# A change to a kernel

A Trainium2 kernel in raw Bass. Each change is traced through the code before it is run; then its result is given, and at the end why.

## The inputs

From the reference program:

~~~python
D_MODEL = 1024
BATCH = 1
SEQ = 256
DEPTH = 1
MEM_LEN = 256
HEAD_DIM = 64
N_HEADS = D_MODEL // HEAD_DIM
N_KV_GROUPS = 4
HEADS_PER_GROUP = N_HEADS // N_KV_GROUPS
CMP_BLOCK = 32
CMP_STRIDE = 16
SEL_BLOCK = 64
SEL_TOP_N = 16
WINDOW = 512
Q_BLOCK = 128
SEL_Q_CHUNK = 16
CONV_CH = D_MODEL
CONV_WIDTH = 31
X_HEADS = 4
X_HEAD_DIM = D_MODEL // X_HEADS
D_FF = int(math.ceil(8 * D_MODEL / 3 / 256)) * 256
REL_BUCKETS = 32
REL_MAX_DIST = 128
EPS = 1e-6
SPLIT_SIZES = (
    2 * CONV_CH,
    N_HEADS * HEAD_DIM,
    N_KV_GROUPS * HEAD_DIM,
    N_KV_GROUPS * HEAD_DIM,
    N_KV_GROUPS * HEAD_DIM,
    N_KV_GROUPS * HEAD_DIM,
    N_KV_GROUPS * HEAD_DIM,
    N_KV_GROUPS * HEAD_DIM,
    3 * N_HEADS,
    D_MODEL,
    D_MODEL,
)
N_IN = sum(SPLIT_SIZES)
SPLIT_POINTS = tuple(int(v) for v in np.cumsum(SPLIT_SIZES)[:-1])
D_MIX = D_MODEL
D_A = D_MIX // 2
D_B = D_MIX - D_A
A_GROUPS = 8
A_GROUP_DIM = D_A // A_GROUPS
CHUNK = 128
B_HEADS = 8
N_KEYS = 128
def setup_inputs(seed=0):
    out = dict(first_inputs(seed))
    for name, value in second_inputs(seed + 1).items():
        if name != "x":
            out[name + "_2"] = value
    return out
def setup_inputs(seed=0):
    import zlib
    import numpy as np
    out = dict(_drawn_inputs(seed))
    spreads = {}
    factors = {'norm_mix_g': 3.104,
     'conv_ln_g': 2.726,
     'norm_x_g': 6.649,
     'ln_v_g_2': 10.55,
     'ln_v_b_2': 9.861,
     'b_spatial_2': 10.412,
     'out_norm_a_g_2': 10.774,
     'out_norm_b_g_2': 10.305,
     'norm2_g_2': 9.936,
     'final_norm_g_2': 8.178,
     'conv_dw_b': 3.234,
     'conv_ln_b': 4.726,
     'norm_ffn_g': 4.305}
    for name, (base, spread) in spreads.items():
        noise = np.random.default_rng([zlib.crc32(name.encode()), seed]).standard_normal(out[name].shape)
        drawn = base * np.exp(spread * noise) if base else spread * noise
        out[name] = __import__('jax').numpy.asarray(drawn.astype(out[name].dtype))
    for name, factor in factors.items():
        out[name] = (out[name] * factor).astype(out[name].dtype)
    return out
~~~

## The kernel

This version passes the check below. Parts that the changes do not touch are left out, as marked.

~~~python
from contextlib import ExitStack
import math
import numpy as np
import concourse.bass as bass
from concourse import mybir
F32 = mybir.dt.float32
F32R = mybir.dt.float32r
U32 = mybir.dt.uint32
ALU = mybir.AluOpType
ACT = mybir.ActivationFunctionType
AX = mybir.AxisListType.X
# ... lines 12 to 18 stand in the diff
EPS = 1e-6
NEG = -1e30
MAX_FLOOR = -1e29
G, R, HD = 4, 4, 64
NH = G * R
CONV_W = 31
CMP_BLOCK, CMP_STRIDE = 32, 16
NCMP = (S - CMP_BLOCK) // CMP_STRIDE + 1
XH, XHD = 4, 256
FC = 22
H2, HD2 = 8, 64
PH, TOPK, NK = 8, 16, 128
NEXP = 128
EARLY = NEXP // 2
TB = 4
BLOCKS = S // TB
STAGES = [("xk", 8), ("xv", 8), ("kc", 2), ("vc", 2), ("uconv", 16), ("q", 8), ("ks", 2), ("kw", 2), ("gates", 1), ("v", 4),
          ("gattn", 8), ("gconv", 8), ("pwout", 16), ("xq", 8), ("xo", 8),
          ("ffn", 3 * FC), ("va", 4), ("q2", 4), ("k2", 4), ("ua", 4), ("v2", 4), ("wout2", 8),
          ("wq2", 2 * PH), ("expert_u", NEXP), ("expert_v", NEXP)]
FIRST, UNITS = {}, 0
HEADS_ALONE = (5, 10, 15)
GATE_UNITS = 16 - len(HEADS_ALONE)
PWOUT = [(0, 0), (0, 1), (0, 2), (1, 0), (0, 3), (1, 1), (0, 4), (1, 2), (0, 5), (1, 3), (0, 6), (1, 4), (0, 7), (1, 5), (1, 6), (1, 7)]
for _name, _n in STAGES:
# ... lines 44 to 46 left out
def build(nc, stream, xT_d, memT_d, cols_d, dw_d, onehot_d, relb_d, pos_d, w1_d, w2_d, ident_d, iota_d,
          lnv_d, rope_d, wsT_d, bs_d, lc_d, skT_d, fg_d, out_d):
    ctx = ExitStack()
    with ctx:
        def sb(name, shape, dt=F32):
            return ctx.enter_context(nc.sbuf_tensor(name, shape, dt))
        def sem(name):
            return ctx.enter_context(nc.semaphore(name))
# ... lines 55 to 91 left out
        bias = at(17408, NH, 384)
# ... lines 93 to 100 left out
        cmid = at(32040, 2, G * NCMP)
        posterm = at(32160, 2)
        kcmp = at(32164, 2 * NCMP)
        gates = at(32194, 3, NH, TT)
# ... lines 105 to 109 left out
        onehot = at(6144, 512)
        relb = at(6656, NH)
        brow = at(6688, 512)
# ... lines 113 to 129 left out
        rinv8 = at(13480, 8, 2)
        qq = at(16384, 2 * PH, S)
        eq = at(16384, P, TOPK)
        prod = at(18432, PH, TOPK, TOPK)
        sc = at(20480, TT, 2 * PH, NK)
        cand = at(20480, TT * PH, TOPK, TOPK)
        rest = at(24576, 256)
        val = at(24832, TT, PH, 2, TOPK)
        idx = at(25344, TT, PH, 2, TOPK).bitcast(U32)
        idxf = at(25856, TT, PH, 2, TOPK)
        cval = at(26368, TT * PH, TOPK)
        cidx = at(26624, TT * PH, TOPK).bitcast(U32)
        cpart = at(26880, 2, TT * PH * TOPK).bitcast(U32)
        cpartf = at(27392, 2, TT * PH * TOPK)
        pick = at(27904, 3, TT, PH * TOPK)
        psm = at(28672, TT * PH)
        iota = at(28688, P)
        skT = at(28816, 2, P)
        iota_k = sb("iota_k", [P, P])
        wall = at(0, P, S)
        act_hot = act2[:].rearrange("p a (b i) -> p (a b) i", i=NEXP)
        std_hot = std[:].rearrange("p (b i) -> p b i", i=NEXP)
        row_hot = [[act_hot[:, j, :] for j in range(TB)], [std_hot[:, 0, :], std_hot[:, 1, :], ident[:], ones[:]]]
        fin = at(0, TT, D)
# ... lines 154 to 160 stand in the diff
        unit_done = sem("unit_done")
        bank_free = [sem(f"bank_free{b}") for b in range(8)]
        act_seq, dve_seq, pool_seq = sem("act_seq"), sem("dve_seq"), sem("pool_seq")
        consts_in, const2_in, lnv_in = sem("consts_in"), sem("const2_in"), sem("lnv_in")
        x_in, mem_in = sem("x_in"), [sem("mem_first"), sem("mem_second")]
        onehot_in = sem("onehot_in")
        w1_in = sem("w1_in")
        init = sem("init")
        norm_sq = sem("norm_sq")
        col_sum = sem("col_sum")
        col_std = sem("col_std")
        silu_done = sem("silu_done")
        ffn_prod = sem("ffn_prod")
        norm_sum = sem("norm_sum")
        norm_out = sem("norm_out")
        opnd_hi = sem("opnd_hi")
        opnd_ready = sem("opnd_ready")
        brow_done = sem("brow_done")
        brow_sb = sem("brow_sb")
        brow_out = sem("brow_out")
        bias_in = sem("bias_in")
        z_in = [sem("kc_shifted"), sem("vc_shifted")]
        gate_sig = sem("gate_sig")
        cmp_h = sem("cmp_h")
        cmp_o = sem("cmp_o")
        taps = sem("taps")
        scores = sem("scores")
        biased = sem("biased")
        exped = sem("exped")
        scale_ready = sem("scale_ready")
        scaled = sem("scaled")
        probsT = sem("probsT")
        attended = sem("attended")
        conv_sum = sem("conv_sum")
        conv_cent = sem("conv_cent")
        conv_sq = sem("conv_sq")
        csum_done = sem("csum_done")
        csum_seq = sem("csum_seq")
        y_split = sem("y_split")
        wout_bank = sem("wout_bank")
        conv_var = sem("conv_var")
        conv_ln = sem("conv_ln")
        conv_act = sem("conv_act")
        y_ready = sem("y_ready")
        xs = sem("xs")
        xs_max = sem("xs_max")
        xs_rinv = sem("xs_rinv")
        xs_scaled = sem("xs_scaled")
# ... lines 209 to 245 left out
        U = FIRST
# ... lines 247 to 255 left out
        def pwout_unit(kind, n):
            return U["pwout"] + PWOUT.index((kind, n))
# ... lines 258 to 262 left out
        def _(sp):
            def load(u, slot, guarded):
                if guarded:
                    sp.wait_ge(lo_ready, u - RING + 1)
                src = stream[u] if isinstance(u, int) else stream[bass.ds(u, 1)].rearrange("a p n -> p (a n)")
# ... lines 268 to 285 left out
        def _(pe):
# ... lines 287 to 303 left out
            def project_cols(u, b, name=None, first=None):
# ... lines 305 to 313 left out
                m.then_inc(unit_done, 1)
# ... lines 315 to 319 left out
            def row_unit(u0, j, b, first=None):
# ... lines 321 to 333 left out
                m.then_inc(unit_done, 1)
# ... lines 335 to 358 left out
            take(2, "brow")
            pe.matmul(bank[2][0:NH, :], relb[0:32], onehot[0:32], start=True, stop=True).then_inc(brow_done, 1)
            pe.wait_ge(init, 2)
            norm(N_MIX)
            project_rows(U["xv"], 0, "xv0")
            project_rows(U["xv"] + 4, 2, "xv1")
            for name in ("kc", "vc", "uconv", "q", "ks", "kw"):
# ... lines 366 to 372 left out
            for l in range(CMP_BLOCK // 2):
                for kv in range(2):
                    m = pe.matmul(bank[kv][kv * HD:(kv + 1) * HD, 0:(G + 1) * NCMP], w1[:, kv, l, :],
                                  z[kv][:, :, 2 * l:2 * l + CMP_STRIDE * (NCMP - 1) + 1:CMP_STRIDE],
# ... lines 377 to 381 left out
            pe.matmul(bank[2][:, 0:G * NCMP], w2[0:HD, 0, :], cmid[0:HD, 0, :], start=True, stop=True).then_inc(cmp_o, 1)
            drained(1)
            take(3, "vcmp")
            for g in range(G):
                m = pe.matmul(bank[3][0:NCMP, g * HD:(g + 1) * HD], cmid[HD:P, 1, g * NCMP:(g + 1) * NCMP], w2[HD:P, 1, 0:HD],
# ... lines 387 to 392 left out
            def nsa_scores(pair):
# ... lines 394 to 401 left out
                for t in range(TT):
                    for hh in (2 * pair, 2 * pair + 1):
                        c, r, g, gp = head(hh)
                        m = pe.matmul(bank[2 * (hh % 2)][:, 384 + t * NCMP:384 + (t + 1) * NCMP], qT[r, c, t * P:(t + 1) * P],
                                      kcmp[r, gp * NCMP:(gp + 1) * NCMP], start=True, stop=True)
                        if t == TT - 1:
                            m.then_inc(scores, 1)
            def nsa_transposes(hh):
                s = hh % 2
                pe.wait_ge(scaled, hh + 1)
                for b in range(2):
# ... lines 413 to 417 left out
                    m = pe.transpose(bank[4 + b][0:NCMP, 384:512], prob[:, s, 768 + b * NCMP:768 + (b + 1) * NCMP], ident[:])
                m.then_inc(probsT, 1)
            def nsa_values(pair):
# ... lines 421 to 434 left out
                for hh in both:
                    c, r, g, gp = head(hh)
                    pe.matmul(o[r, 0:S], vcmp[0:NCMP, gp, r], pT[0:NCMP, hh % 2, :, 384:512], start=False, stop=True,
# ... lines 438 to 441 left out
            for t in range(TT):
                t0 = slice(t * P, (t + 1) * P)
                take(4 + t, ("gates", t))
                for c in range(KC):
                    n0 = slice(c * P, c * P + 3 * NH)
                    o, s = bank[4 + t][:, 0:3 * NH], u % RING
# ... lines 448 to 450 left out
            m.then_inc(unit_done, 1)
# ... lines 452 to 456 left out
            for pair in range(NH // 2):
                nsa_transposes(2 * pair)
                if pair + 1 < NH // 2:
# ... lines 460 to 475 left out
            def rows_out(u, n, xh, xl, name, landed_bank):
# ... lines 477 to 486 left out
                m.then_inc(unit_done, 1)
            for kind, n in PWOUT:
                u = pwout_unit(kind, n)
                if kind == 0:
# ... lines 491 to 556 left out
            def ffn_up(u, slot, b, free, first=None):
# ... lines 558 to 566 left out
                m.then_inc(unit_done, 1)
            def ffn_down(u, slot, f, par, first=False, last=False):
# ... lines 569 to 576 left out
                m.then_inc(unit_done, 1)
# ... lines 578 to 714 left out
            def expert_up(u, slot, b, free, first=None):
# ... lines 716 to 723 left out
                m.then_inc(unit_done, 1)
# ... lines 725 to 759 left out
            def expert_down(u, slot, n, par, last=False):
# ... lines 761 to 767 left out
                        pe.matmul(o, h_hi[:, par, t0], w_hi[:, slot, n0], start=False, stop=False, skip_group_check=True)
                        pe.matmul(o, h_hi[:, par, t0], w_lo[:, slot, n0], start=False, stop=False, skip_group_check=True)
                        m = pe.matmul(o, h_lo[:, par, t0], w_hi[:, slot, n0], start=False, stop=last, skip_group_check=True)
                    if last and t == 0:
                        m.then_inc(fin_bank, 1)
                m.then_inc(unit_done, 1)
            u0 = U["expert_v"]
            with pe.Fori(0, NEXP // RING - 1) as i:
                for k in range(RING):
                    expert_down(i * RING + (u0 + k), (u0 + k) % RING, i * RING + k, k % 2)
            for n in range(NEXP - RING, NEXP):
                expert_down(u0 + n, (u0 + n) % RING, n, n % 2, last=n == NEXP - 1)
        @block.gpsimd
        def _(pool):
            pool.wait_ge(mem_in[0], 16)
            pool.dma_start(xT, xT_d).then_inc(x_in, 16)
            pool.dma_start(onehot[0:32], onehot_d).then_inc(onehot_in, 16)
            pool.dma_start(relb[0:32], relb_d).then_inc(onehot_in, 16)
            pool.dma_start(cols[:, 0:10, :], cols_d).then_inc(consts_in, 16)
            pool.dma_start(ident[:], ident_d).then_inc(consts_in, 16)
            pool.dma_start(dw, dw_d).then_inc(consts_in, 16)
            pool.memset(ones[:], 1.0 / D).then_inc(init, 1)
            pool.memset(eps[:], EPS).then_inc(init, 1)
            pool.memset(vconv[:, :, 0:CONV_W - 1], 0.0).then_inc(init, 1)
            for kv in range(2):
# ... lines 793 to 807 stand in the diff
            pool.dma_start(w2[HD:P, 1, 0:HD], w2_d[1]).then_inc(w1_in, 16)
            for kv in range(2):
                pool.dma_start(z[kv][0:HD, G, 0:CMP_BLOCK], pos_d[kv]).then_inc(w1_in, 16)
                pool.dma_start(z[kv][HD:P, G, 0:CMP_BLOCK - 1], pos_d[kv][:, 1:CMP_BLOCK]).then_inc(w1_in, 16)
            for kv, (name, src) in enumerate((("kc", kcT), ("vc", vcT))):
                for j in range(2):
                    emptied(pool, (name, j))
                for odd in range(2):
# ... lines 816 to 823 stand in the diff
            for hh in range(NH):
                s = hh % 2
                pool.wait_ge(scale_ready, hh + 1)
                pool.wait_ge(exped, hh + 1)
                for b in range(3):
                    for t in range(TT):
                        n0, n1 = [(0, P), (P, 384)][t] if b < 2 else (t * NCMP, (t + 1) * NCMP)
# ... lines 831 to 836 stand in the diff
                        if pair == 0:
                            pool.tensor_tensor(csum, cacc[:, 0, :], cacc[:, 1, :], ALU.add).then_inc(csum_seq, 1)
                        else:
                            pool.wait_ge(csum_seq, 2 * pair - 1)
                            pool.tensor_tensor(csum, csum, cacc[:, 2 * pair, :], ALU.add).then_inc(csum_seq, 1)
                            pool.wait_ge(csum_seq, 2 * pair)
                            ins = pool.tensor_tensor(csum, csum, cacc[:, 2 * pair + 1, :], ALU.add)
                            ins.then_inc(csum_seq if pair < 3 else csum_done, 1)
            for h in range(XH):
                pool.wait_ge(xs_rinv, h + 1)
                emptied(pool, ("xs", h))
                for t in range(TT):
                    v = xprob[:, h % 2, t * S:(t + 1) * S]
                    ins = pool.tensor_scalar(v, v, rinv[:, h % 2, t:t + 1], 1.0, ALU.mult, ALU.mult)
                ins.then_inc(xs_scaled, 1)
            pool.wait_ge(norm_sum, 3)
            for dst, src in ((wsT, wsT_d), (rope, rope_d), (bs, bs_d), (lc, lc_d), (skT, skT_d), (iota, iota_d)):
                pool.dma_start(dst, src).then_inc(const2_in, 16)
            for n in range(2):
                pool.dma_start(lnv[:, n, :], lnv_d[n:n + 1, :].to_broadcast([P, 512])).then_inc(lnv_in, 16)
            for t in range(TT):
                emptied(pool, ("route", t))
            for n in range(BLOCKS):
                q = n % 2
                if n >= 2:
# ... lines 862 to 867 left out
            pool.dma_start(fg, fg_d.to_broadcast([P, D])).then_inc(fg_in, 16)
        @block.scalar
        def _(act):
            rounded, seq = [0], [0]
            def hi(u, slot):
                act.wait_ge(landed[slot], (u - slot) * (16 // RING) + 16)
                if not isinstance(u, int) or u >= RING:
                    act.wait_ge(unit_done, u - RING + 1)
                act.activation(w_hi[:, slot, :], raw[:, slot, :], ACT.Copy).then_inc(hi_ready, 1)
# ... lines 877 to 884 left out
            def from_unit(u):
                hi_to(u + RING)
                act.wait_ge(unit_done, u + 1)
            def copy_cols(name, n, dst, scale=1.0, func=ACT.Copy):
# ... lines 889 to 891 left out
            def copy_rows(name, first, dst, scale=1.0, func=ACT.Copy):
# ... lines 893 to 896 left out
            def norm(k, b=3):
                act.wait_ge(norm_sum, k + 1)
                act.activation(std[:], bank[b][:, 0:S], ACT.Sqrt, bias=eps[:, 0:1]).then_inc(bank_free[b], 1)
# ... lines 900 to 904 left out
                    emptied(act, (name, j))
                    squares(j)
            def scaled_operand(k, gain):
                operand(k, lambda c: xT[:, c, :], lambda c: None, scale=lambda c: cols[:, gain, c:c + 1])
            def operand(k, source, ready, first=0, scale=None):
                hi_to(FIRST_USE[k] + RING - 1)
                act.wait_ge(unit_done, FIRST_USE[k]) if FIRST_USE[k] else None
                for c in range(KC):
                    ready(c)
                    act.activation(a_hi[:, c, :], source(c), ACT.Copy, scale=1.0 if scale is None else scale(c))\
                       .then_inc(opnd_hi, 1)
            def normed_operand(k, n):
                operand(k, lambda c: hf[:, c, :], lambda c: act.wait_ge(norm_out, KC * n + c + 1))
            def row_std(v, n):
                act.wait_ge(stat_ready, n)
                act.activation(v, v, ACT.Sqrt, bias=eps[:, 0:1]).then_inc(stat_std, 1)
            for half in range(2):
                act.wait_ge(mem_in[half], 16)
                for c in range(half * KC // 2, (half + 1) * KC // 2):
                    act.activation(a_hi[:, c, :], hf[:, c, :], ACT.Copy).then_inc(opnd_hi, 1)
                hi_to(half + 1)
            hi_to(RING - 1)
            act.wait_ge(x_in, 16)
            act.activation(sq, xT, ACT.Square).then_inc(norm_sq, 1)
            for j in range(8):
                copy_cols("xk", j, kx[:, j, :])
            act.wait_ge(brow_done, 1)
            act.activation(brow[0:NH, 0:S], bank[2][0:NH, 0:S], ACT.Copy).then_inc(bank_free[2], 1)
            act.wait_ge(init, 2)
            norm(N_MIX)
            for half in range(2):
                copy_rows(f"xv{half}", U["xv"] + 4 * half, [vx[:, t, half * 512:(half + 1) * 512] for t in range(TT)])
            act.wait_ge(consts_in, 48)
            normed_operand(O_MIX, 0)
            for name, dst in (("kc", kcT), ("vc", vcT)):
                for j in range(2):
                    copy_cols(name, j, dst[:, j, :])
            for j in range(KC):
                from_unit(U["uconv"] + 2 * j + 1)
                if j >= 2:
                    emptied(act, ("uconv", 2 * (j - 2)))
                b, _ = filled[("uconv", 2 * j + 1)]
                act.activation(act2[:, j % 2, :], bank[b][:, 0:S], ACT.Sigmoid).then_inc(bank_free[b], 1)
            for j in range(8):
                copy_cols("q", j, qT[:, j, :], scale=HD ** -0.5)
            for name, dst in (("ks", ksT), ("kw", kwT)):
                for j in range(2):
                    copy_cols(name, j, dst[:, j, :])
            for kv in range(2):
                act.wait_ge(cmp_h, kv + 1)
                r = slice(kv * HD, (kv + 1) * HD)
                after(act.activation(posterm[r, kv:kv + 1], bank[kv][r, G * NCMP:G * NCMP + 1], ACT.Copy))
                act.activation(cmid[r, kv, :], bank[kv][r, 0:G * NCMP], ACT.Silu, bias=posterm[r, kv:kv + 1])\
                   .then_inc(bank_free[kv], 1)
            act.wait_ge(cmp_o, 1)
            for odd in range(2):
                r = slice(odd * HD, (odd + 1) * HD)
                k4 = bank[2][r, 0:G * NCMP].rearrange("p (a o n) -> p a o n", a=2, o=2)[:, :, odd, :]
                ins = act.activation(kcmp[r, :].rearrange("p (a n) -> p a n", a=2), k4, ACT.Copy)
            ins.then_inc(bank_free[2], 1)
            act.wait_ge(cmp_o, 2)
            act.activation(vcmp[0:NCMP], bank[3][0:NCMP, 0:2 * P].rearrange("p (a b) -> p a b", a=2), ACT.Copy)\
               .then_inc(bank_free[3], 1)
            def nsa_exp(hh):
                s = hh % 2
                act.wait_ge(biased, hh + 1)
                for b in range(3):
                    for t in range(TT):
                        n0, n1 = [(0, P), (P, 384)][t] if b < 2 else (t * NCMP, (t + 1) * NCMP)
                        v = prob[:, s, 384 * b + n0:384 * b + n1]
                        k = 2 * b + t
                        ins = act.activation(v, v, ACT.Exp, bias=mx[:, s, k:k + 1], accum_out=sums[:, s, k:k + 1])
                ins.then_inc(exped, 1)
            from_unit(U["gates"])
            for t in range(TT):
                b, _ = filled[("gates", t)]
                act.activation(gates[:, :, :, t], bank[b][:, 0:3 * NH].rearrange("p (b h) -> p b h", b=3), ACT.Sigmoid)\
# ... lines 982 to 986 left out
            def gate_copy(n, b=7):
                act.wait_ge(unit_done, U["gattn"] + n + 1)
                dst = gatt[:, n, :] if n < KC else gcon[:, n - KC, :]
                act.activation(dst, bank[b][:, 0:S], ACT.Copy).then_inc(bank_free[b], 1)
            def probs_out(hh):
# ... lines 992 to 995 left out
                for b in range(2):
                    act.activation(pT[:, s, b, :], bank[4 + b][:, :], ACT.Copy).then_inc(bank_free[4 + b], 1)
            for pair in range(NH // 2):
# ... lines 999 to 1004 left out
                if pair + 1 < NH // 2:
# ... lines 1006 to 1008 left out
                if pair + 1 < NH // 2:
# ... lines 1010 to 1025 left out
            act.activation(std[:], bank[1][:, 0:S], ACT.Sqrt, bias=eps[:, 0:1]).then_inc(bank_free[1], 1)
            for c in range(KC):
                act.wait_ge(conv_ln, c + 1)
                act.activation(sq[:, c, :], hf[:, c, :], ACT.Silu, bias=cols[:, CONV_LNB, c:c + 1]).then_inc(conv_act, 1)
# ... lines 1030 to 1035 left out
            for i, (kind, n) in enumerate(PWOUT):
                hi_to(U["pwout"] + i + RING)
                if kind == 1 and n + 2 < KC or i == 1 or i == 2:
                    k = n + 2 if kind == 1 else i - 1
                    act.wait_ge(y_ready, k + 1)
                    if k >= 2:
                        act.wait_ge(unit_done, pwout_unit(1, k - 2) + 1)
                    act.activation(h_hi[:, k % 2, :], hf[:, k, :], ACT.Copy).then_inc(opnd_hi, 1)
            def tail_operand(name, k, gain, released):
                act.wait_ge(unit_done, FIRST_USE[k] - 1)
                for c in range(KC):
                    emptied(act, (name, c // 2))
                    if c == released:
                        act.wait_ge(unit_done, FIRST_USE[k])
                    act.activation(a_hi[:, c, :], xT[:, c, :], ACT.Copy, scale=cols[:, gain, c:c + 1]).then_inc(opnd_hi, 1)
# ... lines 1051 to 1053 left out
            def x_exp(h):
# ... lines 1055 to 1058 left out
                for t in range(TT):
                    ins = act.activation(xprob[:, s, t * S:(t + 1) * S], bank[6][:, t * S:(t + 1) * S], ACT.Exp,
                                         bias=mx[:, s, t:t + 1], accum_out=sums[:, s, t:t + 1])
                ins.then_inc(bank_free[6], 1)
            def x_copy(h):
# ... lines 1064 to 1066 left out
                act.activation(xpT[:, h % 2, :], bank[7][:, :], ACT.Copy).then_inc(bank_free[7], 1)
            def x_hi(h):
                for k in range(2):
# ... lines 1070 to 1072 left out
                    act.activation(dst[:, c, :], bank[(4 if h else 2) + k][:, 0:S], ACT.Copy).then_inc(opnd_hi, 1)
# ... lines 1074 to 1102 left out
            def ffn_hi(par, f):
                act.wait_ge(ffn_prod, f + 1)
                act.activation(h_hi[:, par, :], act2[:, par, :], ACT.Copy).then_inc(hid_hi, 1)
# ... lines 1106 to 1135 left out
            def copy_scaled(name, dst, col, func=ACT.Copy):
# ... lines 1137 to 1146 left out
            def rotated_copies(n):
                for half in range(2):
                    act.wait_ge(qk_t, 2 * n + half + 1)
                    act.activation(qk2T[:, n, 2 * half:2 * half + 2, :].rearrange("p a b -> p (a b)"), bank[6 + half][:, :],
                                   ACT.Copy).then_inc(bank_free[6 + half], 1)
# ... lines 1152 to 1154 left out
            def exp2(h):
                s = h % 2
                act.wait_ge(s2_biased, h + 1)
                for t in range(TT):
                    v = prob2[:, s, t * S:(t + 1) * S]
                    ins = act.activation(v, v, ACT.Exp, bias=mx[:, s, t:t + 1], accum_out=sums[:, s, t:t + 1])
                ins.then_inc(s2_exp, 1)
            def probs_copy(h):
                act.wait_ge(p2t, h + 1)
                act.activation(pT2[:, h, :], bank[5][:, :], ACT.Copy).then_inc(bank_free[5], 1)
            def mix_hi(half):
                for c in range(4 * half, 4 * half + 4):
                    act.wait_ge(mix_t, c + 1)
                    act.activation(a_hi[:, c, :], bank[c][:, 0:S], ACT.Copy, scale=cols[:, G_OUT2, c:c + 1]).then_inc(opnd_hi, 1)
# ... lines 1169 to 1189 left out
            def subkey_copy(hp):
                act.wait_ge(sk_s, hp + 1)
                b, _ = filled[("sk", hp)]
                act.activation(sc[:, :, hp, :], bank[b][:, 0:S].rearrange("p (t k) -> p t k", t=TT), ACT.Copy)\
                   .then_inc(bank_free[b], 1)
            for j in range(2 * PH):
                copy_cols("wq2", j, qq[:, j, :])
                if j == 1:
                    act.wait_ge(col_sum, 2)
                    act.activation(rcol, bank[6][:, 0:2 * TT:2], ACT.Sqrt, bias=eps[:, 0:1]).then_inc(bank_free[6], 1)
# ... lines 1200 to 1205 left out
            def early_gelu(i, k):
                u = u0 + k
                hi(i * RING + (u + 3), (u + 3) % RING)
                act.wait_ge(unit_done, i * RING + (u + 1))
                tile = wall[:, bass.ds(i * RING + k, 1), :].rearrange("p a t -> p (a t)")
# ... lines 1211 to 1217 left out
            for t in range(TT):
                act.wait_ge(route_t, t + 1)
                act.activation(routeT[:, :, t * P:(t + 1) * P], bank[6 + t][:, 0:384].rearrange("p (a b) -> p a b", a=3), ACT.Copy)\
# ... lines 1221 to 1226 left out
            def hidden_hi(n, par):
                act.activation(h_hi[:, par, :], wall[:, bass.ds(n, 1), :].rearrange("p a t -> p (a t)"), ACT.Copy)\
                   .then_inc(ehid_hi, 1)
            for n in range(BLOCKS):
# ... lines 1231 to 1237 left out
                act.wait_ge(unit_done, u0 + n + 1)
# ... lines 1239 to 1242 left out
            def down(i, k):
                n = i * RING + k
                act.wait_ge(unit_done, n + u0)
# ... lines 1246 to 1258 left out
            for n in range(NEXP - RING, NEXP - 1):
                act.wait_ge(unit_done, u0 + n)
# ... lines 1261 to 1270 left out
            def fin_std(t):
                act.wait_ge(stat_ready, TT + 3 + t)
                act.activation(rinv[:, 0, t:t + 1], rinv[:, 0, t:t + 1], ACT.Sqrt, bias=eps[:, 0:1], scale=1.0 / D).then_inc(stat_std, 1)
# ... lines 1274 to 1276 left out
            act.wait_ge(unit_done, UNITS)
# ... lines 1278 to 1280 left out
        def _(dve):
# ... lines 1282 to 1294 left out
            def from_unit(u):
                lo_to(u + RING)
                dve.wait_ge(unit_done, u + 1)
# ... lines 1298 to 1304 left out
                       .then_inc(norm_out, 1)
            def scaled_rest(k, gain):
                lo_to(FIRST_USE[k] + RING - 1)
                for c in range(KC):
                    dve.wait_ge(opnd_hi, KC * k + c + 1)
                    dve.scalar_tensor_tensor(a_lo[:, c, :], xT[:, c, :], cols[:, gain, c:c + 1], a_hi[:, c, :].bitcast(F32),
                                             ALU.mult, ALU.subtract).then_inc(opnd_ready, 1)
            def operand_rest(k, source):
                lo_to(FIRST_USE[k] + RING - 1)
                h0 = KC * k
                for c in range(KC):
                    dve.wait_ge(opnd_hi, h0 + c + 1)
                    dve.tensor_tensor(a_lo[:, c, :], source(c), a_hi[:, c, :].bitcast(F32), ALU.subtract)\
                       .then_inc(opnd_ready, 1)
            def residual(name):
                for j in range(KC):
                    from_unit(U[name] + j)
                    b, _ = filled[(name, j)]
                    dve.tensor_tensor(xT[:, j, :], bank[b][:, 0:S], xT[:, j, :], ALU.add).then_inc(bank_free[b], 1)
                for j in range(KC):
                    emptied(dve, (name, j))
            for half in range(2):
                for c in range(half * KC // 2, (half + 1) * KC // 2):
                    dve.wait_ge(opnd_hi, c + 1)
                    dve.tensor_tensor(a_lo[:, c, :], hf[:, c, :], a_hi[:, c, :].bitcast(F32), ALU.subtract).then_inc(opnd_ready, 1)
                lo_to(half + 1)
            lo_to(RING - 1)
            dve.wait_ge(onehot_in, 32)
            dve.memset(brow[0:NH, S:2 * S], NEG).then_inc(brow_sb, 1)
            dve.wait_ge(consts_in, 48)
            dve.tensor_tensor(cols[:, G_BOTH, :], cols[:, G_FINAL, :], cols[:, G_NORM1, :], ALU.mult)
            dve.memset(mean2[:, :, 0], 1.0 / D)
            dve.scalar_tensor_tensor(mean2[:, :, 1], cols[:, G_FINAL, :], 1.0 / D, cols[:, G_FINAL, :], ALU.mult, ALU.mult)
            lo_to(U["xv"] + RING)
            normed(N_MIX, G_MIX, hf)
            operand_rest(O_MIX, lambda c: hf[:, c, :])
            dve.wait_ge(init, 3)
            dve.wait_ge(brow_out, 16)
            def glu(j):
                dve.wait_ge(unit_done, U["uconv"] + 2 * j + 2)
                emptied(dve, ("uconv", 2 * j + 1))
                b, _ = filled[("uconv", 2 * j)]
                dve.tensor_tensor(vconv[:, j, CONV_W - 1:], bank[b][:, 0:S], act2[:, j % 2, :], ALU.mult)\
                   .then_inc(bank_free[b], 1)
                emptied(dve, ("uconv", 2 * j))
            def tap(n):
                pair, k, c = n // (2 * CONV_W), n // 2 % CONV_W, n % 2
                c += 2 * pair
                v, w = vconv[:, c, k:k + S], dw[:, c, k:k + 1]
                if k == 0:
                    ins = dve.tensor_scalar(cacc[:, c, :], v, w, cols[:, CONV_B, c:c + 1], ALU.mult, ALU.add)
                else:
                    dve.wait_ge(taps, n - 1)
                    ins = dve.scalar_tensor_tensor(cacc[:, c, :], v, w, cacc[:, c, :], ALU.mult, ALU.add)
                ins.then_inc(taps, 1)
            tapped = [0]
            def some_taps(count):
                for n in range(tapped[0], min(tapped[0] + count, KC * CONV_W)):
                    tap(n)
                tapped[0] = min(tapped[0] + count, KC * CONV_W)
            for u in range(U["kc"], U["gates"]):
                lo_to(u + RING)
                j = u - U["uconv"] - 2
                if 0 <= j < 2 * KC and j % 2 == 0:
                    glu(j // 2)
                if u >= U["uconv"] + 4:
                    some_taps(3 if u < U["q"] else 4)
# ... lines 1372 to 1377 stand in the diff
                    return dve.tensor_tensor_reduce(out, scored, distances, 1.0, MAX_FLOOR, ALU.add, ALU.max, mx[:, s, n:n + 1])
                for b in (1, 0):
                    for t in range(TT):
                        n0, n1 = ((0, P), (P, 384))[t]
                        ins = with_bias(prob[:, s, 384 * b + n0:384 * b + n1], bank[2 * s + b][:, n0:n1],
                                        bias[:, hh, P:S] if t == 0 else bias[:, hh, 0:S], 2 * b + t)
                    if b:
                        ins.then_inc(bank_free[2 * s + b], 1)
                for t in range(TT):
                    j0 = CMP_BLOCK - 1 + P * (1 - t)
                    ins = with_bias(prob[:, s, 768 + t * NCMP:768 + (t + 1) * NCMP],
                                    bank[2 * s][:, 384 + t * NCMP:384 + (t + 1) * NCMP],
                                    bias[:, hh, j0:j0 + CMP_STRIDE * (NCMP - 1) + 1:CMP_STRIDE], 4 + t)
                ins.then_inc(bank_free[2 * s], 1)
                for b in (1, 0):
                    emptied(dve, ("s", b, hh))
                dve.tensor_scalar(mx[:, s, :], mx[:, s, :], -1.0, None, ALU.mult).then_inc(biased, 1)
            def nsa_scale(hh):
                s = hh % 2
                dve.wait_ge(exped, hh + 1)
                after(dve.tensor_scalar(rinv[:, s, :], sums[:, s, :], 1e-30, None, ALU.max))
                after(dve.reciprocal(rinv[:, s, :], rinv[:, s, :]))
                r3 = rinv[:, s, :].rearrange("p (b t) -> p b t", b=3)
                dve.tensor_tensor(r3, r3, gates[:, :, hh, :], ALU.mult).then_inc(scale_ready, 1)
            def nsa_out(c):
                dve.wait_ge(attended, 2 * c + 2)
                b, _ = filled[("o", c)]
                dve.tensor_copy(qT[:, c, :], bank[b][:, 0:S]).then_inc(bank_free[b], 1)
# ... lines 1406 to 1412 stand in the diff
            lo_to(U["v"] + RING)
            for t in range(TT):
                emptied(dve, ("gates", t))
            nsa_scale(0)
            some_taps(2)
            lo_to(U["v"] + 1 + RING)
            nsa_scale(1)
            for j in range(2, 4):
                some_taps(3)
                lo_to(U["v"] + j + RING)
            for pair in range(NH // 2):
                if pair + 1 < NH // 2:
                    nsa_bias(2 * pair + 2)
                    nsa_bias(2 * pair + 3)
                if gate_unit(2 * pair) is not None:
                    lo_to(U["gattn"] + gate_unit(2 * pair) + RING)
                if pair + 1 < NH // 2:
                    nsa_scale(2 * pair + 2)
                some_taps(6)
                if pair + 1 < NH // 2:
                    nsa_scale(2 * pair + 3)
                nsa_out(pair)
                if gate_unit(2 * pair + 1) is not None:
                    lo_to(U["gattn"] + gate_unit(2 * pair + 1) + RING)
# ... lines 1437 to 1454 left out
            def mixed_chunk(j):
                lo_to(pwout_unit(0, j) + RING)
                dve.wait_ge(unit_done, pwout_unit(0, j) + 1)
# ... lines 1458 to 1475 left out
            def add_bank(name, b, landed_bank, units):
                if b < 3:
                    dve.wait_ge(landed_bank, b + 1)
                else:
                    dve.wait_ge(unit_done, units)
# ... lines 1481 to 1554 left out
            def ffn_pre(u, par):
                dve.wait_ge(unit_done, u + 1)
                dve.tensor_tensor(act2[:, par, :], bank[4 + 2 * par][:, 0:S], std[:], ALU.mult)\
                   .then_inc(bank_free[4 + 2 * par], 1)
            def ffn_gate(u, par, f, n):
                dve.wait_ge(unit_done, u + 2)
# ... lines 1561 to 1624 left out
            def rotate(name, rows, t):
                emptied(dve, (name, t))
                x3 = rows[:, t, :].rearrange("p (a b) -> p a b", b=32)
                xh = rows[:, t, :].rearrange("p (h a b) -> p h a b", a=2, b=32)
                ca = tmpA[:, t, :].rearrange("p (h a b) -> p h a b", a=2, b=32)
                sa = tmpB[:, t, :].rearrange("p (h a b) -> p h a b", a=2, b=32)
                for k, dst in enumerate((tmpA, tmpB)):
                    ins = dve.tensor_tensor(dst[:, t, :].rearrange("p (a b) -> p a b", b=32), x3,
                                            rope[:, t, k, :].unsqueeze(1).to_broadcast([P, 16, 32]), ALU.mult)
# ... lines 1634 to 1640 left out
            for name, rows, beside in (("q2", q2, "k2"), ("k2", k2, "ua")):
                lo_to(U[beside] + RING)
                rotate(name, rows, 0)
                lo_to(U[beside] + 1 + RING)
                rotate(name, rows, 1)
# ... lines 1646 to 1751 left out
            for t in range(TT):
                after(dve.tensor_tensor(cand[:, t * PH:(t + 1) * PH, :, :], val[:, t, :, 0, :].unsqueeze(3).to_broadcast([P, PH, TOPK, TOPK]),
                                        val[:, t, :, 1, :].unsqueeze(2).to_broadcast([P, PH, TOPK, TOPK]), ALU.add))
# ... lines 1755 to 1757 left out
            dve.tensor_tensor(pick[:, 2, :, :].rearrange("p t (h k) -> p (t h) k", k=TOPK), cval,
                              cval[:, :, 0:1].to_broadcast([P, TT * PH, TOPK]), ALU.subtract).then_inc(c_sub, 1)
# ... lines 1760 to 1763 left out
            for t in range(TT):
                for k in range(2):
                    early_lo(2)
                    after(dve.tensor_tensor(eq, cpartf[:, k, t * P:(t + 1) * P].unsqueeze(2).to_broadcast([P, P, TOPK]),
                                            iota_k[:, 0:TOPK].unsqueeze(1).to_broadcast([P, P, TOPK]), ALU.is_equal))
                    early_lo(2)
                    after(dve.tensor_tensor(prod, eq.rearrange("p (h k) j -> p h k j", h=PH),
                                            idxf[:, t, :, k, :].unsqueeze(2).to_broadcast([P, PH, TOPK, TOPK]), ALU.mult))
# ... lines 1772 to 1777 left out
            for t in range(TT):
                w3 = pick[:, 2, t, :].rearrange("p (h k) -> p h k", k=TOPK)
                dve.tensor_tensor(w3, w3, psm[:, t * PH:(t + 1) * PH].unsqueeze(2).to_broadcast([P, PH, TOPK]), ALU.mult)\
# ... lines 1781 to 1805 left out
            def hidden_lo(n, par):
                dve.wait_ge(ehid_hi, n + 1)
                dve.tensor_tensor(h_lo[:, par, :], wall[:, bass.ds(n, 1), :].rearrange("p a t -> p (a t)"),
# ... lines 1809 to 1851 left out
def distance_buckets():
    n = np.arange(S)
    nf = np.maximum(n, 1).astype(np.float32)
    large = 16 + (np.log(nf / np.float32(16)) / np.float32(math.log(8)) * np.float32(16)).astype(np.int32)
    return np.where(n < 16, n, np.minimum(large, 31))
def kernel(**inputs):
# ... lines 1858 to 1863 left out
    cut = np.cumsum([2 * D, NH * HD] + [G * HD] * 6 + [3 * NH, D, D])
    wu, wq, wkc, wvc, wks, wvs, wkw, wvw, wg, wgc, wga = np.split(w, cut[:-1], axis=1)
    glu = np.stack([wu[:, :D].reshape(D, KC, P), wu[:, D:].reshape(D, KC, P)], axis=2).reshape(D, 2 * D)
    wg = wg.reshape(D, 3, NH)[:, [1, 2, 0]][:, :, heads].reshape(D, 3 * NH)
    gates = np.concatenate([wg, np.zeros((D, P - 3 * NH), np.float32)], axis=1)
    xkv, fin, fout = a["xkv_w"][0], a["ffn_in_w"][0], a["ffn_out_w"][0]
    F = FC * P
    fa, fb, fd = c_units(fin[:, :F]), c_units(fin[:, F:]), fout.reshape(FC, P, D)
    ffn = [fa[0], fb[0]]
    for f in range(1, FC):
        ffn += [fa[f], fb[f], fd[f - 1]]
    ffn.append(fd[FC - 1])
    pw, wout = c_units(a["conv_pw_w"][0][:, feats]), a["w_out"][0][feats].reshape(KC, P, D)
    w2i = a["w_in_2"][0]
    eu = a["expert_u_2"][0].reshape(NEXP, P, KC, P).transpose(0, 3, 2, 1).reshape(NEXP, P, D)
    ev = a["expert_v_2"][0].reshape(NEXP, P, D)
    stream = np.concatenate([
        c_units(xkv[:, :D]), r_units(xkv[:, D:D + 512]), r_units(xkv[:, D + 512:]), c_units(wkc), c_units(wvc),
        c_units(glu), c_units(wq[:, feats]), c_units(wks), c_units(wkw), c_units(gates),
        r_units(np.concatenate([wvs, wvw], axis=1)), c_units(wga[:, feats]), c_units(wgc[:, feats]),
        np.stack([(pw, wout)[kind][n] for kind, n in PWOUT]), c_units(a["xq_w"][0]), a["xo_w"][0].reshape(KC, P, D),
        np.stack(ffn)] + [r_units(w2i[:, 512 * n:512 * (n + 1)]) for n in (1, 2, 3, 0, 4)] + [
        a["w_out_2"][0].reshape(KC, P, D), c_units(a["w_query_2"][0]), eu, ev])
    cols = np.stack([chunks(v)[:, :, 0] for v in (
        a["norm_mix_g"][0], a["norm_x_g"][0], a["norm_ffn_g"][0], a["final_norm_g"], a["norm1_g_2"][0], a["norm2_g_2"][0],
        a["conv_dw_b"][0], a["conv_ln_g"][0], a["conv_ln_b"][0],
        np.concatenate([a["out_norm_a_g_2"][0], a["out_norm_b_g_2"][0]]))], axis=1)
    onehot = np.zeros((32, 512), np.float32)
    m = np.arange(S)
    onehot[distance_buckets()[S - 1 - m], m] = 1.0
    q, k = np.arange(S)[:, None], np.arange(S)[None, :]
    seen = (np.abs(q - k) <= 64).astype(int) + ((q - k) % 4 == 0) + ((q - k) % 16 == 0)
    lc = np.where(seen > 0, np.log(np.maximum(seen, 1)), NEG).astype(np.float32).reshape(TT, P, S).transpose(1, 0, 2)
    inv = (1.0 / (np.float32(10000.0) ** (np.arange(0, HD2, 2, dtype=np.float32) / np.float32(HD2)))).astype(np.float32)
    ang = np.arange(S, dtype=np.float32)[:, None] * inv[None, :]
    rope = np.stack([np.cos(ang), np.sin(ang)], axis=1).astype(np.float32).reshape(TT, P, 2, 32).transpose(1, 0, 2, 3)
    host = {
        "stream": stream, "xT": chunks(a["x"][0].T), "memT": chunks(a["mem"][0].T), "cols": cols,
        "dw": chunks(a["conv_dw_w"][0].T), "onehot": onehot, "relb": a["rel_bias"][:, heads],
        "pos": a["cmp_pos"][0].transpose(0, 2, 1), "w1": a["cmp_w1"][0].reshape(2, CMP_BLOCK // 2, P, HD).transpose(0, 2, 1, 3).reshape(2, P, -1), "w2": a["cmp_w2"][0],
        "ident": np.eye(P, dtype=np.float32), "iota": np.tile(np.arange(P, dtype=np.float32), (P, 1)),
        "lnv": np.stack([a["ln_v_g_2"][0], a["ln_v_b_2"][0]]), "rope": rope,
        "wsT": a["w_spatial_2"][0].transpose(2, 0, 1), "bs": a["b_spatial_2"][0].T, "lc": lc,
        "skT": a["sub_keys_2"][0].transpose(2, 0, 1), "fg": a["final_norm_g_2"][None, :],
    }
    nc = bacc.Bacc("TRN2", target_bir_lowering=False, num_devices=1)
    args, arrays = [], {}
    for name, v in host.items():
        arrays[f"in_{name}"] = np.ascontiguousarray(v)
        args.append(nc.dram_tensor(f"in_{name}", v.shape, F32, kind="ExternalInput").ap())
    out = nc.dram_tensor("out_rows", (S, D), F32, kind="ExternalOutput").ap()
    build(nc, *args, out)
    r = run_bass_kernel_spmd(nc, [arrays], core_ids=[0])
    return r.results[0]["out_rows"].reshape(1, S, D)
~~~

## The check

Each version is built for the chip and then run in the instruction-level simulator with its race detector on. The run must end, and the outputs must be finite and agree with the reference within bounds. A version can fail by a data race, a semaphore race, a deadlock, NaN or inf, wrong values, a read of memory that it has not written, or a refusal by the build. The simulator fills memory that was never written with NaN and refuses most reads of bytes that still belong to an earlier tile.

## Change 1, to the kernel above

~~~diff
--- before.py
+++ after.py
@@ -12,7 +12,6 @@
 P = 128
 S = 256
 TT = S // P
-SHIFTS = 16
 D = 1024
 KC = D // P
 RING = 4
@@ -154,7 +153,7 @@
         fsq = at(2048, TT, D)
         fg = hot[:].rearrange("p q t i -> p (q t i)")
         bank = [ctx.enter_context(nc.psum_tensor(f"bank{b}", [P, 512], F32)) for b in range(8)]
-        bias_d = nc.dram_tensor("bias_rows", [NH, SHIFTS, 512], F32, kind="Internal")
+        bias_d = nc.dram_tensor("bias_rows", [NH, 512], F32, kind="Internal")
         landed = [sem(f"unit_landed{s}") for s in range(RING)]
         hi_ready = sem("hi_ready")
         lo_ready = sem("lo_ready")
@@ -793,15 +792,12 @@
                 pool.memset(z[kv][:, G, :], 0.0).then_inc(pool_seq, 1)
             emptied(pool, "brow")
             pool.wait_ge(brow_sb, 1)
-            pool.dma_start(bias_d.ap(), brow[0:NH].unsqueeze(1).to_broadcast([NH, SHIFTS, 512])).then_inc(brow_out, 16)
+            pool.dma_start(bias_d.ap(), brow[0:NH]).then_inc(brow_out, 16)
             pool.wait_ge(brow_out, 16)
-            def bias_rows(group, after_units):
-                pool.wait_ge(unit_done, after_units)
-                p0 = group * SHIFTS
-                rows = bass.AP(bias_d, P - 1 - p0, [[511, SHIFTS], [SHIFTS * 512, NH], [1, 384]])
-                pool.dma_start(bias[p0:p0 + SHIFTS, :, :], rows).then_inc(bias_in, 16)
-            for group in range(4):
-                bias_rows(group, U["xv"] + 1 + 3 * group)
+            def bias_rows(pair):
+                rows = bass.AP(bias_d, 2 * pair * 512 + P - 1, [[-1, P], [512, 2], [1, 384]])
+                pool.dma_start(bias[:, 2 * pair:2 * pair + 2, :], rows).then_inc(bias_in, 16)
+            bias_rows(0)
             pool.wait_ge(pool_seq, 2)
             pool.dma_start(w2[0:HD, 0, 0:HD], w2_d[0]).then_inc(w1_in, 16)
             pool.dma_start(w2[0:HD, 0, HD:P], w2_d[0]).then_inc(w1_in, 16)
@@ -816,8 +812,7 @@
                     r = slice(odd * HD, (odd + 1) * HD)
                     pool.dma_start(z[kv][0:HD, odd:G:2, :], src[r, :, :]).then_inc(z_in[kv], 16)
                     pool.dma_start(z[kv][HD:P, odd:G:2, 0:S - 1], src[r, :, 1:S]).then_inc(z_in[kv], 16)
-            for group in range(4, P // SHIFTS):
-                bias_rows(group, U["uconv"] + 2 + 3 * (group - 4))
+            bias_rows(1)
             for kv in range(2):
                 pool.wait_ge(unit_done, U["uconv"] + 14 + 3 * kv)
                 pool.dma_start(w1[:, kv, :, :].rearrange("p a b -> p (a b)"), w1_d[kv]).then_inc(w1_in, 16)
@@ -831,6 +826,8 @@
                         v = prob[:, s, 384 * b + n0:384 * b + n1]
                         ins = pool.tensor_scalar(v, v, rinv[:, s, 2 * b + t:2 * b + t + 1], 1.0, ALU.mult, ALU.mult)
                 ins.then_inc(scaled, 1)
+                if s and hh // 2 + 2 < NH // 2:
+                    bias_rows(hh // 2 + 2)
                 for pair, after_head in enumerate((1, 2, 11, NH - 1)):
                     if hh == after_head:
                         pool.wait_ge(taps, 2 * CONV_W * (pair + 1))
@@ -1372,6 +1369,7 @@
             def nsa_bias(hh):
                 s = hh % 2
                 dve.wait_ge(scores, hh + 1)
+                dve.wait_ge(bias_in, 16 * (hh // 2 + 1))
                 if hh >= 2:
                     dve.wait_ge(probsT, hh - 1)
                 def with_bias(out, scored, distances, n):
@@ -1406,7 +1404,6 @@
             some_taps(22)
             lo_to(U["gates"] + RING)
             some_taps(16)
-            dve.wait_ge(bias_in, 16 * (P // SHIFTS))
             nsa_bias(0)
             nsa_bias(1)
             some_taps(18)
~~~

### Trace

1. The hunks, in order.
   - The constant `SHIFTS = 16` goes.
   - `bias_d` shrinks from `[NH, SHIFTS, 512]` to `[NH, 512]` in DRAM.
   - On the Pool queue the store into `bias_d` loses its broadcast. The first four group loads, each behind a `unit_done` wait, become one `bias_rows(0)` writing `bias[:, 0:2, :]`.
   - Groups 4 to 7, also behind `unit_done` waits, become `bias_rows(1)`, placed after the z loads.
   - The Pool head loop gains `bias_rows(hh // 2 + 2)` at odd heads.
   - `nsa_bias` gains `dve.wait_ge(bias_in, 16 * (hh // 2 + 1))`.
   - The single DVE wait for `bias_in` at 128 goes.

2. Names. `SHIFTS` is used in the old `bias_d`, the old store, the old loads and the removed wait, and all of these go. `bias_d` is still an Internal DRAM tensor. Its store reads `brow[0:NH]`, `[16, 512]`, and the destination is `[16, 512]`. The store is issued behind `emptied(pool, "brow")` and `pool.wait_ge(brow_sb, 1)`, which cover the ACT copy and the memset halves of `brow`. Nothing changes there.

3. Are the new source addresses right and inside the tensor? The AP is `[[-1, P], [512, 2], [1, 384]]` with offset `2 * pair * 512 + 127`.
   - Pair 0, partition 0, head 0 reads elements 127 to 510. Partition 127 reads 0 to 383.
   - Pair 3, partition 64, second head starts at 3072 + 127 - 64 + 512 = 3647, which is row 7, column 63.
   - Pair 7, partition 0, second head ends at 7168 + 127 + 512 + 383 = 8190, below 8192. The lowest address of that pair is 7168.
   
   The old form gave partition p0 + i the offset 127 - p0 + 511i, which is shift row i at column 127 - p0 - i. That is the same column 127 - p, so the values match. The step of -1 is on the DRAM side only. On the SBUF side partitions come from dim 0, and the slice is `[128, 2, 384]`, equal in shape to the source. The innermost run is contiguous, and there are 256 such runs in all. Source overlap is permitted for a read.

4. Who orders the loads after the store into `bias_d`? `pool.wait_ge(brow_out, 16)` stands before `bias_rows(0)` on the issuing engine, and `brow_out` shows one increment of 16. The full count has arrived, so the store has landed. All later loads follow on the same queue after that wait. This read after write is closed.

5. Does dropping the `unit_done` waits expose older contents of `bias`, columns 17408 to 23551? The old first group waited for 9 units. The new pair 0 starts after `brow` is emptied, and the PE issues `brow` after the eight xk units. It writes columns 17408 to 18175. Any earlier owners of the region would lie among the left-out allocations, so no overlap can be shown. Pairs 1 to 7 write 768 columns each, later in the program. `qq` and `sc`, which share this range, belong to the routing phase and come after the NSA heads. No fault is established here.

6. Are all pairs issued, and in an order that cannot hang? Pairs 0 and 1 come before the loop. At hh = 1 the condition 0 + 2 < 8 issues pair 2, at hh = 3 pair 3, and at hh = 11 pair 7. At hh = 13, 6 + 2 is not below 8. That makes eight loads and 128 counts. `nsa_bias(4)` needs count 48, which needs the Pool past hh = 1. That needs `scale_ready` 2 and `exped` 2, and `nsa_scale(1)` precedes `nsa_bias(4)` on DVE. `nsa_bias(14)` needs 128, from hh = 11, and `nsa_scale(11)` stands in iteration pair = 4 while `nsa_bias(14)` stands in pair = 6. No cycle appears in the printed lines.

7. Which increments can meet the DVE wait at 16? Every load uses `.then_inc(bias_in, 16)` on one semaphore. `bias_rows(0)` is issued, followed by w2, pos and z loads, then `bias_rows(1)`. Between the two the Pool waits on `pool_seq` and on the kc and vc banks being emptied. None of those waits concerns `bias_in`, and none follows from load 0 having landed. Load 1 can therefore be in flight with load 0. DVE reaches `nsa_bias(0)` and asks only for 16.

8. Is the pair ordered by its shared queue? The Trainium skill's DMA page says that the semaphore counts sixteen engines finishing independently. It also says that two in-flight DMAs sharing one semaphore let a wait for the first pass on the second's early increments. For SWDGE all 16 engines post +1 each. For example, twelve counts from load 0 and four from load 1 make 16 while four engines' shares of load 0 are missing. The same page denies that sharing an engine or queue orders DMAs as a completion semaphore does. By its own count, the wait at 16 is not tied to load 0.

9. Did the prior form have this exposure? It had one wait, for 16 * 8 = 128, the total of every load, so no subset could meet it. Other partial waits are split by semaphore, as with `mem_first` and `mem_second`. The change replaces a total with running thresholds.

10. Later thresholds. The wait for 32 at `nsa_bias(2)` has loads 0 and 1 before it. Load 2 is issued after scaling hh = 1, which needs `nsa_scale(1)`, earlier on DVE than `nsa_bias(2)`, so load 2 may be in flight. The wait for 48 at `nsa_bias(4)` comes after `nsa_scale(3)`, which lets the Pool issue load 3. From 48 on, each middle threshold can be met by the next load's counts. The last, 128, is the total and is sound.

11. Overwrites by the new loads: each pair has its own slice of `bias`, so no earlier pair's reader is touched. The added DMA sits after `ins.then_inc(scaled, 1)` and shares no bytes with `prob`.

12. Weighing. Addresses, values, store order and progress all close. What remains is the `bias_in` count at 48 and onward, which the program permits on any timing because nothing orders load k's completion before load k + 1's increments. The first meeting point is DVE's wait for 48 at `nsa_bias(4)`. A consequent stale read of `bias` is the secondary form. The forecast is a semaphore race; the doubt is whether the detector treats loads of one Pool queue as ordered.

Verdict before the run: it fails with a semaphore race (chance of passing: 17 in 100).

### Result

The version was refused by the build.

~~~text
ValueError: I-6099: neuron-cc cannot compile the DMA traced at kernel.py:799. Its source access pattern on bias_rows is [[-1, 128], [512, 2], [1, 384]] ([step, count] in elements, after Bass reshaped it to match the other side), starting at element 127. Dim 0 has a step of -1, and only a later dim may step backwards through DRAM. Issue one DMA for each step of dim 0, or copy in forward order and reorder afterwards (a matmul with a flipped identity reverses the partitions of finite values).
  line 1913, in kernel: r = run_bass_kernel_spmd(nc, [arrays], core_ids=[0])
~~~

## Trying a fix

The message names a DMA traced at line 799, with source `[[-1, 128], [512, 2], [1, 384]]` starting at element 127: the load in `bias_rows(0)`. Change 1's `[-1, P]` makes dim 0 step backwards through DRAM, which step 3 accepted and neuron-cc does not. Dim 0 must remain the partitions of `bias`. The old step, 511, was one stored row of 512 minus one column, but 16 copies served only 16 partitions. With P copies, one forward step serves all 128: partition p reads row p from column 127 - p. This keeps one load per pair; one DMA per partition would need 128. Steps 7, 8 and 10 name a second fault, the shared `bias_in`: load 3 is ordered after neither load 2's increments nor DVE's wait for 48. With separate semaphores for even and odd pairs, the next load on each is issued only after DVE's waits for the previous one.

~~~diff
--- before.py
+++ after.py
@@ -154,5 +154,5 @@
         fg = hot[:].rearrange("p q t i -> p (q t i)")
         bank = [ctx.enter_context(nc.psum_tensor(f"bank{b}", [P, 512], F32)) for b in range(8)]
-        bias_d = nc.dram_tensor("bias_rows", [NH, 512], F32, kind="Internal")
+        bias_d = nc.dram_tensor("bias_rows", [NH, P, 512], F32, kind="Internal")
         landed = [sem(f"unit_landed{s}") for s in range(RING)]
         hi_ready = sem("hi_ready")
@@ -178,5 +178,5 @@
         brow_sb = sem("brow_sb")
         brow_out = sem("brow_out")
-        bias_in = sem("bias_in")
+        bias_in = [sem("bias_even"), sem("bias_odd")]
         z_in = [sem("kc_shifted"), sem("vc_shifted")]
         gate_sig = sem("gate_sig")
@@ -793,9 +793,9 @@
             emptied(pool, "brow")
             pool.wait_ge(brow_sb, 1)
-            pool.dma_start(bias_d.ap(), brow[0:NH]).then_inc(brow_out, 16)
+            pool.dma_start(bias_d.ap(), brow[0:NH].unsqueeze(1).to_broadcast([NH, P, 512])).then_inc(brow_out, 16)
             pool.wait_ge(brow_out, 16)
             def bias_rows(pair):
-                rows = bass.AP(bias_d, 2 * pair * 512 + P - 1, [[-1, P], [512, 2], [1, 384]])
-                pool.dma_start(bias[:, 2 * pair:2 * pair + 2, :], rows).then_inc(bias_in, 16)
+                rows = bass.AP(bias_d, 2 * pair * P * 512 + P - 1, [[511, P], [P * 512, 2], [1, 384]])
+                pool.dma_start(bias[:, 2 * pair:2 * pair + 2, :], rows).then_inc(bias_in[pair % 2], 16)
             bias_rows(0)
             pool.wait_ge(pool_seq, 2)
@@ -1370,5 +1370,5 @@
                 s = hh % 2
                 dve.wait_ge(scores, hh + 1)
-                dve.wait_ge(bias_in, 16 * (hh // 2 + 1))
+                dve.wait_ge(bias_in[hh // 2 % 2], 16 * (hh // 4 + 1))
                 if hh >= 2:
                     dve.wait_ge(probsT, hh - 1)
~~~

All source steps are now positive, and pair 7 ends at element 1048447 of 1048576. Pair p + 2 is issued after `scale_ready` reaches 2p + 2, which follows DVE's waits for pair p, so neither semaphore has an early uncounted increment. The store grows to 4 MiB and 2048 runs, 128 per engine if spread evenly. One more semaphore is used. Any earlier owners of `bias` in left-out lines, now without the `unit_done` waits, are the main remaining risk. Chance of passing: 82 in 100.

The patched version passed the check.

The run confirms that the patched version builds and passes, though it was not run on a chip. No run tested the split of `bias_in` alone. The patch cures the refusal and keeps the loads per pair, but gives up the compact `bias_d` and the plain store: each head now has 128 stored copies, where the original kernel had 16. "All source steps are now positive" holds for the loads; the store's broadcast source has a step of 0.

## Why change 1 failed

The rule comes from the message: only a later dim may step backwards through DRAM. The partitions of `bias` stand in dim 0, so the sign of their source step decides the case. Before the change, the pattern `[[511, SHIFTS], [SHIFTS * 512, NH], [1, 384]]` protected these lines, because every step in it was positive.

On a chip. The build refuses this version, so no program exists and nothing reaches a chip.

The trace in hindsight. Step 3 went wrong. It proved the addresses and values right, and passed the sign with "The step of -1 is on the DRAM side only". That treated the SBUF partition rule as the only limit on dim 0. The printed diff held a clue: the removed code paid for 16 copies of each row and a step of 511 to reach the same values with every step positive. A limit on negative leading steps would explain that, though the rule itself is stated by the message.

Step 12 then ranked a possible simulator fault first and left out the build, which comes before it.

Steps 7, 8 and 10 name a second fault, one `bias_in` shared by loads that can be in flight together. It is a real race by the order of the code: load 3's increments are ordered neither after DVE's wait at 48 nor after the increments of load 2. The build stopped before any run could show it. The patched version mends it with `bias_in[pair % 2]` on the Pool queue and the matching wait in `nsa_bias`: the next load of a parity is issued only after heads whose bias step waited for the previous one.

To carry over. When a change rewrites a DMA's DRAM access pattern, check the sign of the dim 0 step as well as the addresses: this build refuses a negative one, while a later dim may step backwards. A replaced layout that spent copies to keep every step positive is a reason to look there.
